# A change to a kernel

A Trainium2 kernel in raw Bass. Each change is traced through the code before it is run; then its result is given, and at the end why.

## The inputs

From the reference program:

~~~python
D_MODEL = 1024
BATCH = 1
SEQ = 512
DEPTH = 2
CHUNK = 64
N_A_LAYERS = DEPTH // 2
N_B_LAYERS = DEPTH - N_A_LAYERS
GMLP_BLOCK = 128
GMLP_WIDTH = D_MODEL
GMLP_GROUPS = 8
GMLP_GROUP_DIM = GMLP_WIDTH // GMLP_GROUPS
ATTN_HEADS = 16
HEAD_DIM = D_MODEL // ATTN_HEADS
LEFT_CHUNKS = 8
BAND_CHUNKS = LEFT_CHUNKS + 1
BAND = BAND_CHUNKS * CHUNK
REL_CLIP = 256
FFN_HIDDEN = 4 * D_MODEL
RMS_EPS = 1e-6
LN_EPS = 1e-5
NEG_INF = -1e30
DEPTH_2 = 1
Q_BLOCK = 128
ROPE_THETA = 10000.0
EPS = 1e-6
GN_EPS = 1e-5
NEG_BIG = -1e30
A_HEADS = 8
A_HEAD_DIM = 64
IDX_HEADS = 8
IDX_DIM = 64
TOPK_MAX = 256
A_WIDTH = A_HEADS * A_HEAD_DIM
R_HEADS = 4
R_QK_DIM = 128
R_V_DIM = 256
R_WIDTH = R_HEADS * R_V_DIM
D_FF = 2816
PLE_DIM = 256
IN_WIDTH = sum(IN_SPLITS)
_drawn_inputs = setup_inputs
def setup_inputs(seed=0):
    out = dict(first_inputs(seed))
    for name, value in second_inputs(seed + 1).items():
        if name != "x":
            out[name + "_2"] = value
    return out
def setup_inputs(seed=0):
    import zlib
    import numpy as np
    out = dict(_drawn_inputs(seed))
    spreads = {}
    factors = {'a_ln_b': 6.324,
     'ffn1_norm_2': 8.0,
     'mix_norm_2': 4.918,
     'ret_gn_2': 8.0,
     'ffn2_norm_2': 8.0,
     'ple_norm_2': 64.0,
     'p_2': 3.166,
     'w_ple_gate_2': 4.689,
     'w_ple_proj_2': 3.167}
    for name, (base, spread) in spreads.items():
        noise = np.random.default_rng([zlib.crc32(name.encode()), seed]).standard_normal(out[name].shape)
        drawn = base * np.exp(spread * noise) if base else spread * noise
        out[name] = __import__('jax').numpy.asarray(drawn.astype(out[name].dtype))
    for name, factor in factors.items():
        out[name] = (out[name] * factor).astype(out[name].dtype)
    return out
~~~

## The kernel

This version passes the check below. Parts that the changes do not touch are left out, as marked.

~~~python
from contextlib import ExitStack, contextmanager
import concourse.bass as bass
from concourse import mybir
F32 = mybir.dt.float32
F32R = mybir.dt.float32r
I32 = mybir.dt.int32
ALU = mybir.AluOpType
ACT = mybir.ActivationFunctionType
AX = mybir.AxisListType.X
P = 128
SEQ = 512
D = 1024
DT = D // P
TT = SEQ // P
SLOTS = 4
UNIT = DT * P
CH = 64
HD = 64
FFN_A = 4096 // P
FFN_B = 2816 // P
NEG = -1e30
TAKEN = -3e38
TWO_PI = 6.283185307179586
# ... lines 24 to 26 left out
PI_DOWN = 3.1415925
ROUND = 12582912.0
# ... lines 29 to 31 left out
def groups_of(tiles):
    return [min(DT, tiles - g) for g in range(0, tiles, DT)]
PRODUCTS = (("gmlp_v", 8), ("gmlp_u", 8), ("gmlp_out", 8), ("ffn_a0", 2 * FFN_A),
# ... lines 35 to 38 left out
FIRST = {name: sum(n for _, n in PRODUCTS[:k]) for k, (name, _) in enumerate(PRODUCTS)}
UNITS = sum(n for _, n in PRODUCTS)
def weight_plan():
    full = UNIT
    last = groups_of(FFN_B)[-1] * P
    wide_b = 2 * FFN_B + 8 * (len(groups_of(FFN_B)) - 1)
    plan = [((FIRST["ffn_b1"] + wide_b) // 4, [full] * 4), (2, [last] * 4),
            ((FIRST["merge"] - FIRST["mix_heads"]) // 4, [full] * 4), (1, [full] * 3),
            (8, [full // 2, full, full, full]),
            ((8 + wide_b) // 4, [full] * 4), (2, [last] * 4),
            (4, [full, full // 4] * 2)]
    assert sum(n * len(c) for n, c in plan) == UNITS
    return plan
class Count:
    def __init__(self, sem, n=0):
        self.sem, self.n, self.terms = sem, n, []
    def now(self, back=0):
        value = self.n - back
        for i, per in self.terms:
            if per:
                value = i * per + value
        return value
    def next(self, k=1):
        self.n += k
        return self.now()
@contextmanager
def loop(eng, times, counts):
    counts = [(c, per) for c, per in counts if per]
    starts = [c.n for c, _ in counts]
    with eng.Fori(0, times) as i:
        for c, per in counts:
            c.terms.append((i, per))
        yield i
    for (c, per), start in zip(counts, starts):
        assert c.n - start == per, (c.sem, c.n - start, per)
        c.terms.pop()
        c.n = start + times * per
def program(nc, xT, weights, gains, cols, lng, lnb, bs, wsT, rel, pos, ident_d, decay, pT, out):
    with ExitStack() as ctx:
        def at(name, kb, shape, dt=F32):
            return nc.alloc_sbuf_tensor_at(name, shape, dt, offset=16512 + int(kb * 1024))
        H = at("H", 0, [P, DT, SEQ])
        M = at("M", 16, [P, DT, SEQ])
        VT = at("VT", 16, [P, TT, D])
        MGL = at("MGL", 16, [P, DT, SEQ], F32R)
        XH = at("XH", 32, [P, DT, SEQ], F32R)
        XL = at("XL", 48, [P, DT, SEQ], F32R)
        BIAS = at("BIAS", 32, [P, 16, SEQ])
        HH = at("HH", 64, [P, DT, SEQ], F32R)
        HL = at("HL", 80, [P, DT, SEQ], F32R)
        LNG = at("LNG", 64, [P, D])
        LNB = at("LNB", 68, [P, D])
        BS = at("BS", 72, [P, DT, P])
        WST = at("WST", 76, [P, DT, P])
        AQIQ = at("AQIQ", 64, [P, 8, SEQ])
        AK = at("AK", 80, [P, SEQ])
        IK = at("IK", 82, [P, SEQ])
        AVW = at("AVW", 84, [P, TT, P])
        SC = at("SC", 86, [P, 1280])
        MK = at("MK", 91, [P, 1280])
        DECAY = at("DECAY", 64, [P, 4, SEQ])
        YN = at("YN", 72, [P, TT, 256])
        RAW = at("RAW", 96, [P, SLOTS, UNIT])
        WH = at("WH", 112, [P, SLOTS, UNIT], F32R)
        WL = at("WL", 128, [P, SLOTS, UNIT], F32R)
        R1 = at("R1", 144, [P, DT, SEQ])
        MGH = at("MGH", 144, [P, DT, SEQ], F32R)
        PTH = at("PTH", 144, [P, 2, SEQ], F32R)
        PTL = at("PTL", 148, [P, 2, SEQ], F32R)
        PRAW = at("PRAW", 152, [P, 2, SEQ])
        R2 = at("R2", 160, [P, DT, SEQ])
        YAH = at("YAH", 160, [P, 4, SEQ], F32R)
        YAL = at("YAL", 168, [P, 4, SEQ], F32R)
        T = at("T", 176, [P, 4, SEQ])
        SS = at("SS", 184, [P, SEQ])
        RI = at("RI", 186, [P, SEQ])
        PB = at("PB", 188, [P, 3, SEQ])
        PTB = at("PTB", 194, [P, 2, SEQ])
        ROT = at("ROT", 188, [P, 4, SEQ])
        VP = at("VP", 198, [P, 2, TT, P])
        KR = at("KR", 198, [P, SEQ])
        POS = at("POS", 200, [P, SEQ], I32)
        IDENT = at("IDENT", 202, [P, P])
        ONES = at("ONES", 202.5, [P, P])
        GAIN = at("GAIN", 203, [P, 15 * DT])
        COL = at("COL", 203.5, [P, 8])
        RT = at("RT", 203.5625, [P, 8])
        NM = at("NM", 203.625, [P, 4])
        SUM = at("SUM", 203.6875, [P, 4])
        REC = at("REC", 203.75, [P, 4])
        TOP = at("TOP", 203.8125, [P, 8])
        BN = at("BN", 204, [P, TT, 2, 6])
        MV = at("MV", 204.25, [P, TT, 2])
        SD = at("SD", 204.3125, [P, 4])
        RSD = at("RSD", 204.375, [P, 4])
        QP, KP = T[:, 0:2, :], T[:, 2:4, :]
        COS64, SIN64, COS128, SIN128 = (ROT[:, n, :] for n in range(4))
        PS = ctx.enter_context(nc.psum_tensor("PS", [P, 8, SEQ], F32))
        def sem(name):
            return ctx.enter_context(nc.semaphore(name))
        landed = [sem(f"weights_landed{n}") for n in range(SLOTS)]
        high_split = sem("weights_high_split")
        weights_split = sem("weights_split")
        units_done = sem("units_done")
        evacuated = sem("evacuated")
# ... lines 144 to 169 left out
        def gain(g, t):
            return GAIN[:, g * DT + t:g * DT + t + 1]
        def col(c):
            return COL[:, c:c + 1]
        def n_of(t):
            return P * (t + 1)
        def off(t):
            return P * (t * (t + 1) // 2)
        block = ctx.enter_context(nc.Block())
        @block.sync
        def _(sp):
            split = Count(weights_split)
            u = column = 0
            for times, widths in weight_plan():
                per = sum(widths)
                def body(i):
                    c = column
                    for s, w in enumerate(widths):
                        slot = (u + s) % SLOTS
                        sp.wait_ge(weights_split, split.next())
                        src = weights[:, c:c + w] if i is None else weights[:, bass.ds(i * per + c, w)]
                        sp.dma_start(RAW[:, slot, 0:w], src).then_inc(landed[slot], 16)
                        c += w
                if times == 1:
# ... lines 194 to 201 left out
        def _(pool):
# ... lines 203 to 209 left out
            for times, widths in weight_plan():
                def body():
                    for s, w in enumerate(widths):
                        slot = (u + s) % SLOTS
                        pool.wait_ge(landed[slot], land[slot].next(16))
                        pool.wait_ge(units_done, done.next())
                        raw = RAW[:, slot, 0:w]
                        nc.gpsimd.tensor_tensor(WH[:, slot, 0:w], raw, ONES[:, 0:1].to_broadcast([P, w]),
                                                ALU.mult).then_inc(high_split, 1)
                        pool.wait_ge(high_split, high.next())
                        nc.gpsimd.tensor_tensor(WL[:, slot, 0:w], raw, WH[:, slot, 0:w].bitcast(F32),
                                                ALU.subtract).then_inc(weights_split, 1)
                n = len(widths)
                if times == 1:
# ... lines 224 to 229 left out
        def _(pe):
# ... lines 231 to 235 left out
            st, sr, pr, pt = Count(staged), Count(s_read), Count(p_ready), Count(pt_ready)
            def product(tiles, xh, xl, ready=None):
                slot = split.n % SLOTS
                pe.wait_ge(weights_split, split.next())
                pe.wait_ge(evacuated, bank.next())
                for k in range(tiles):
                    if ready is not None:
                        pe.wait_ge(ready.sem, ready.now(back=tiles - 1 - k))
                    w = slice(k * P, k * P + P)
                    nc.tensor.matmul(PS[:, slot, :], WH[:, slot, w], xh[:, k, :], start=(k == 0), stop=False)
                    nc.tensor.matmul(PS[:, slot, :], WH[:, slot, w], xl[:, k, :], start=False, stop=False)
                    last = nc.tensor.matmul(PS[:, slot, :], WL[:, slot, w], xh[:, k, :],
                                            start=False, stop=(k == tiles - 1))
                last.then_inc(units_done, 1)
            def together(*units):
                first = split.n
                deepest = max(tiles for tiles, *_ in units)
                for k in range(deepest):
                    for s, (tiles, xh, xl, ready) in enumerate(units):
                        slot = (first + s) % SLOTS
                        kk = k - (deepest - tiles)
                        if k == 0:
                            pe.wait_ge(weights_split, split.next())
                            pe.wait_ge(evacuated, bank.next())
                        if kk < 0:
                            continue
                        if all(ready is not before for *_, before in units[:s]):
                            pe.wait_ge(ready.sem, ready.now(back=tiles - 1 - kk))
                        w = slice(kk * P, kk * P + P)
                        nc.tensor.matmul(PS[:, slot, :], WH[:, slot, w], xh[:, kk, :], start=(kk == 0), stop=False)
                        nc.tensor.matmul(PS[:, slot, :], WH[:, slot, w], xl[:, kk, :], start=False, stop=False)
                        last = nc.tensor.matmul(PS[:, slot, :], WL[:, slot, w], xh[:, kk, :],
                                                start=False, stop=(kk == tiles - 1))
                        if kk == tiles - 1:
                            last.then_inc(units_done, 1)
            def products(xh, xl, ready=None):
                if ready is not None:
                    together(*[(DT, xh, xl, ready)] * 4)
                    for s in range(4):
                        product(DT, xh, xl)
                else:
                    with loop(pe, 2, [(split, 4), (bank, 4)]):
                        for s in range(4):
                            product(DT, xh, xl)
            def products_token_major(ready=None):
                with loop(pe, 2, [(split, 4), (bank, 4)]):
                    first = split.n
                    for q in range(4):
                        slot = split.n % SLOTS
                        pe.wait_ge(weights_split, split.next())
                        if q == 0:
                            pe.wait_ge(evacuated, bank.next(4))
                        for kk in range(2):
                            k = 2 * q + kk
                            if ready is not None:
                                pe.wait_ge(ready.sem, ready.now(back=DT - 1 - k))
                            w = slice(kk * SEQ, kk * SEQ + SEQ)
                            for j in range(TT):
                                tok = slice(j * P, j * P + P)
                                for n, (x, wt) in enumerate(((XH, WH), (XL, WH), (XH, WL))):
                                    last = nc.tensor.matmul(PS[:, (first + j) % SLOTS, :], x[:, k, tok],
                                                            wt[:, slot, w], start=(k == 0 and n == 0),
                                                            stop=(k == DT - 1 and n == 2))
                        last.then_inc(units_done, 1)
            def stat(token_major=False):
                pe.wait_ge(ss_ready, ss.next(DT))
                if token_major:
                    for j in range(TT):
                        nc.tensor.matmul(PS[:, 5, j:j + 1], SS[:, j * P:j * P + P], ONES[:, 0:1],
                                         start=True, stop=True)
                nc.tensor.matmul(PS[:, 4, :], ONES[:], SS[:], start=True, stop=True).then_inc(stat_ready, 1)
            def ffn(tiles, gated):
                sizes = groups_of(tiles)
                ups = 2 if gated else 1
                def group(size, first=False):
                    if first:
                        together(*[(DT, XH, XL, xr)] * 4)
                    with loop(pe, size * ups // 4 - first, [(split, 4), (bank, 4)]):
                        for s in range(4):
                            product(DT, XH, XL)
                    hr.next(size)
                    together(*[(size, HH, HL, hr)] * 4)
                    for s in range(4):
                        product(size, HH, HL)
                per = 8 * ups + 8
                group(DT, first=True)
                with loop(pe, len(sizes) - 2, [(split, per), (bank, per), (hr, DT)]):
                    group(DT)
                group(sizes[-1])
            def attention(rounds, k_of, v_of):
                pe.wait_ge(evacuated, bank.now() + SLOTS)
                with loop(pe, rounds, [(st, 2), (sr, 16), (pr, 16), (pt, 16), (hr, 2)]):
                    sr0, pr0, pt0 = sr.n, pr.n, pt.n
                    def scores(n):
                        a, hh, t = n // 8, n // 4 % 2, n % 4
                        if n % 8 == 0:
                            pe.wait_ge(staged, st.next())
                        if n >= 2:
                            sr.n = sr0 + n - 1
                            pe.wait_ge(s_read, sr.now())
                        r = slice(hh * HD, hh * HD + HD)
                        nc.tensor.matmul(PS[:, 4 + n % 2, 0:n_of(t)], QP[r, a, t * P:t * P + P],
                                         k_of(a)[r, 0:n_of(t)], start=True, stop=True).then_inc(s_done, 1)
                    def transposes(n):
                        pr.n = pr0 + n + 1
                        pe.wait_ge(p_ready, pr.now())
                        if n >= 2:
                            pt.n = pt0 + n - 1
                            pe.wait_ge(pt_ready, pt.now())
                        for k in range(n % 4 + 1):
                            last = nc.tensor.transpose(PS[:, 6 + n % 2, k * P:k * P + P],
                                                       PB[:, n % 3, k * P:k * P + P], IDENT[:])
                        last.then_inc(t_done, 1)
                    def values(n):
                        a, hh, t = n // 8, n // 4 % 2, n % 4
                        pt.n = pt0 + n + 1
                        pe.wait_ge(pt_ready, pt.now())
                        if n == 0:
                            pe.wait_ge(h_ready, hr.now())
                        for k in range(t + 1):
                            last = nc.tensor.matmul(PS[hh * HD:hh * HD + HD, a, t * P:t * P + P],
                                                    v_of(a, hh, k), PTB[:, n % 2, k * P:k * P + P],
                                                    start=(k == 0), stop=(k == t))
                        last.then_inc(pv_done, 1)
# ... lines 360 to 364 left out
                        if n >= 3:
                            values(n - 3)
                    sr.n = sr0 + 16
                    hr.next(2)
            pe.wait_ge(in_const, 48)
            pe.wait_ge(ones_set, 1)
            stat(token_major=True)
            xr.next(DT)
            products_token_major(xr)
            products(XH, XL)
            pe.wait_ge(in_gmlp, 64)
            pe.wait_ge(v_normed, 1)
            for g in range(DT):
                if g >= 4:
                    pe.wait_ge(gate_read, g - 3)
                for n in range(TT):
                    last = nc.tensor.matmul(PS[:, 4 + g % 4, n * P:n * P + P], VT[:, n, g * P:g * P + P],
                                            WST[:, g, :], start=True, stop=True)
                last.then_inc(gate_done, 1)
            xr.next(DT)
            products(XH, XL, xr)
            stat()
            stat()
            xr.next(DT)
            ffn(FFN_A, False)
            stat()
            stat(token_major=True)
            xr.next(DT)
            products_token_major(xr)
            products(XH, XL)
            hr.next(DT)
            products(HH, HL, hr)
            attention(4, lambda a: KP[:, a, :], lambda a, hh, k: VP[:, a, k, hh * HD:hh * HD + HD])
            pe.wait_ge(h_ready, hr.now())
            products(HH, HL)
            stat()
            stat()
            xr.next(DT)
            ffn(FFN_A, False)
            stat()
            stat()
            xr.next(DT)
            ffn(FFN_B, True)
            stat(token_major=True)
            xr.next(DT)
            products(XH, XL, xr)
            for s in range(3):
                product(DT, XH, XL)
            pe.wait_ge(evacuated, bank.now() + SLOTS)
            for j in range(TT):
                last = nc.tensor.transpose(PS[:, 4, j * P:j * P + P], T[:, 0, j * P:j * P + P], IDENT[:])
            last.then_inc(avw_done, 1)
            pe.wait_ge(index_ready, 1)
            for n in range(32):
# ... lines 419 to 422 left out
                nc.tensor.matmul(PS[:, 4 + n % 4, 0:n_of(t)], AQIQ[r, 4 + h // 2, t * P:t * P + P],
                                 IK[r, 0:n_of(t)], start=True, stop=True).then_inc(index_done, 1)
            products(XH, XL)
            products_token_major()
            attention(2, lambda a: AK[:, :], lambda a, hh, k: AVW[:, k, 0:HD])
            kr, sp_, ny, cp = Count(ret_k), Count(ret_p), Count(ret_n), Count(ret_c)
            with loop(pe, 4, [(kr, 1), (sp_, 4), (ny, 4)]) as h:
                pe.wait_ge(ret_k, kr.next())
                for k in range(TT):
                    nc.tensor.matmul(PS[:, 4 + k, 0:SEQ - k * P], KR[:, k * P:k * P + P],
                                     R1[:, bass.ds(2 * h, 1), k * P:SEQ], start=True, stop=True).then_inc(ret_s, 1)
                for t in range(TT):
                    pe.wait_ge(ret_p, sp_.next())
# ... lines 436 to 447 left out
            products(XH, XL)
            pe.wait_ge(h_ready, hr.now())
            hr.next(DT)
            with loop(pe, 8, [(split, 4), (bank, 4)]):
                product(4, YAH, YAL)
                product(DT, XH, XL)
                product(DT, HH, HL, hr)
                product(DT, XH, XL)
            hr.next(DT)
            products(MGH, MGL, hr)
            stat()
            xr.next(DT)
            ffn(FFN_B, True)
            stat()
            xr.next(DT)
            hr.next(2)
            together((DT, XH, XL, xr), (2, PTH, PTL, hr), (DT, XH, XL, xr), (2, PTH, PTL, hr))
            with loop(pe, 3, [(split, 4), (bank, 4)]):
                for s in range(2):
                    product(DT, XH, XL)
                    product(2, PTH, PTL)
            stat()
        @block.scalar
        def _(act):
            S = nc.scalar
# ... lines 473 to 480 left out
            def passed():
                act.sem_inc(act_go, 1)
            def square(src):
                if sq.n >= 2:
                    act.wait_ge(ss_ready, sq.now(back=1))
                S.activation(T[:, sq.n % 2, :], src, ACT.Square).then_inc(sq_ready, 1)
                sq.next()
            def pre_norm(gs, free, ready):
                for t in range(DT):
                    act.wait_ge(ready.sem, ready.next())
                    square(H[:, t, :])
                    if t == 0:
                        act.wait_ge(units_done, free + SLOTS)
                    for g, dst in gs:
                        S.activation(dst[:, t, :], H[:, t, :], ACT.Copy, scale=gain(g, t)).then_inc(xh_ready, 1)
            def branch_squares(first):
                ev.n = SLOTS + first
                for t in range(DT):
                    act.wait_ge(evacuated, ev.next())
                    square(M[:, t, :])
            def stat(token_major=False):
                act.wait_ge(stat_ready, sr.next())
                if token_major:
                    S.activation(RT[:, 0:4], PS[:, 5, 0:4], ACT.Sqrt, bias=col(C_EPS6), scale=1.0 / D)\
                     .then_inc(root_ready, 1)
                S.activation(RI[:], PS[:, 4, :], ACT.Sqrt, bias=col(C_EPS6), scale=1.0 / D).then_inc(root_ready, 1)
            def ffn(first, tiles, gated):
                sizes = groups_of(tiles)
                ev.n = SLOTS + first
                def up_plain(n):
                    with loop(act, n // 4, [(ev, 4), (me, 4)]) as i:
                        for s in range(4):
                            act.wait_ge(evacuated, ev.next())
                            S.activation(T[:, 1, :], T[:, 0, :], ACT.Square).then_inc(act_self, 1)
                            act.wait_ge(act_self, me.next())
                            passed()
                            S.activation(HH[:, bass.ds(i * 4 + s, 1), :], T[:, 1:2, :], ACT.Copy)\
                             .then_inc(act_out, 1)
                def up_gated(n):
                    with loop(act, n // 2, [(ev, 4), (ta, 2)]) as i:
                        for s in range(2):
                            act.wait_ge(evacuated, ev.next())
                            S.activation(T[:, 1, :], T[:, 0, :], ACT.Silu).then_inc(act_out, 1)
                            ev.next()
                            act.wait_ge(to_act, ta.next())
                            passed()
                            S.activation(HH[:, bass.ds(i * 2 + s, 1), :], T[:, 2:3, :], ACT.Copy)\
                             .then_inc(act_out, 1)
                up, ups = (up_gated, 2) if gated else (up_plain, 1)
                with loop(act, len(sizes) - 1, [(ev, DT * ups + DT), (ta, DT if gated else 0),
                                                (me, 0 if gated else DT)]):
                    up(DT)
                    ev.next(DT)
                up(sizes[-1])
            def attention(rounds, stage, oh):
                with loop(act, rounds, [(mx, 16), (td, 16), (pv, 16)]) as i:
                    stage(i)
                    mx0, td0, pv0 = mx.n, td.n, pv.n
                    for n in range(18):
                        if n < 16:
                            t = n % 4
                            mx.n = mx0 + n + 1
                            act.wait_ge(max_done, mx.now())
                            p = PB[:, n % 3, 0:n_of(t)]
                            S.activation(p, p, ACT.Exp, bias=NM[:, t:t + 1],
                                         accum_out=SUM[:, t:t + 1]).then_inc(exp_done, 1)
                        if n >= 2:
                            c = n - 2
                            td.n = td0 + c + 1
                            act.wait_ge(t_done, td.now())
                            if c >= 2:
                                pv.n = pv0 + c - 1
                                act.wait_ge(pv_done, pv.now())
                            S.activation(PTB[:, c % 2, 0:n_of(c % 4)], PS[:, 6 + c % 2, 0:n_of(c % 4)],
                                         ACT.Copy).then_inc(pt_ready, 1)
                        if n in (11, 17):
                            a = (n - 11) // 6
                            pv.n = pv0 + 8 * a + 8
                            act.wait_ge(pv_done, pv.now())
                            passed()
                            S.activation(oh[:, bass.ds(i * 2 + a, 1), :], PS[:, a:a + 1, :], ACT.Copy)\
# ... lines 562 to 564 left out
            for t in range(DT):
                square(H[:, t, :])
                S.activation(XH[:, t, :], H[:, t, :], ACT.Copy, scale=gain(G_MIX0, t)).then_inc(xh_ready, 1)
            stat(token_major=True)
            for j in range(2 * TT):
# ... lines 570 to 577 left out
            for g in range(DT):
                act.wait_ge(to_act, ta.next())
                S.activation(XH[:, g, :], T[:, g % 2, :], ACT.Copy).then_inc(xh_ready, 1)
            branch_squares(FIRST["gmlp_out"])
            stat()
# ... lines 583 to 588 left out
            stat(token_major=True)
            act.wait_ge(units_done, FIRST["att_q"] + SLOTS)
            for h in range(0, 16, 2):
                act.dma_start(BIAS[:, h:h + 2, :], rel[:, h:h + 2, :]).then_inc(in_bias, 16)
            act.wait_ge(evacuated, FIRST["att_out"] + SLOTS)
            def stage_pairs(i):
                for a in range(2):
                    f = bass.ds(i * 2 + a, 1)
                    S.activation(QP[:, a:a + 1, :], R1[:, f, :], ACT.Copy)
                    S.activation(KP[:, a:a + 1, :], R2[:, f, :], ACT.Copy)
                    S.activation(VP[:, a, :, :], VT[:, :, bass.ds(i * 256 + a * P, P)], ACT.Copy)\
                     .then_inc(staged, 1)
# ... lines 601 to 617 left out
            def swap_halves(half):
                for b in range(0, P, half):
                    o = b + half if b // half % 2 == 0 else b - half
                    last = S.activation(T[o:o + half, 1, :], T[b:b + half, 0, :], ACT.Copy)
                last.then_inc(act_out, 1)
# ... lines 623 to 642 left out
            def stage_q(i):
                for a in range(2):
                    S.activation(QP[:, a:a + 1, :], AQIQ[:, bass.ds(i * 2 + a, 1), :], ACT.Copy)\
                     .then_inc(staged, 1)
# ... lines 647 to 657 left out
            for f in range(DT):
                act.wait_ge(evacuated, ev.next())
                S.activation(T[:, 1, :], T[:, 0, :], ACT.Silu).then_inc(act_out, 1)
                act.wait_ge(to_act, ta.next())
                S.activation(HH[:, f, :], T[:, 2, :], ACT.Copy).then_inc(act_out, 1)
            with loop(act, 8, [(ev, 4), (ta, 1)]) as f:
                for s in range(2):
# ... lines 665 to 668 left out
                S.activation(MGH[:, bass.ds(f, 1), :], T[:, 3:4, :], ACT.Copy).then_inc(act_out, 1)
            pre_norm([(G_B_FFN2, XH)], FIRST["mix_out"], ev)
            stat()
            ffn(FIRST["ffn_b2"], FFN_B, True)
            act.dma_start(PRAW[:], pT).then_inc(in_p, 16)
            pre_norm([(G_B_PLE, XH)], FIRST["ple"] - DT, hn)
            stat()
            act.wait_ge(in_p, 16)
            for k in range(2):
                S.activation(PTH[:, k, :], PRAW[:, k, :], ACT.Copy).then_inc(act_out, 1)
            ev.n = SLOTS + FIRST["ple"]
            for t in range(DT):
                act.wait_ge(evacuated, ev.next())
                S.activation(T[:, 3, :], T[:, 2, :], ACT.Sigmoid).then_inc(act_out, 1)
                ev.next()
                act.wait_ge(residual, hn.next())
                square(H[:, t, :])
# ... lines 686 to 691 left out
        def _(dve):
            dve.sem_inc(evacuated, SLOTS)
            V = nc.vector
# ... lines 695 to 699 left out
            def link(ins):
                ins.then_inc(dve_self, 1)
                dve.wait_ge(dve_self, me.next())
            def passed():
                dve.sem_inc(dve_go, 1)
            def unit():
                slot = done.n % SLOTS
                dve.wait_ge(units_done, done.next())
                return PS[:, slot, :]
            def add_square(first):
                if not first:
                    dve.wait_ge(ss_ready, ss.now())
                slot = sq.n % 2
                dve.wait_ge(sq_ready, sq.next())
                if first:
                    V.tensor_copy(SS[:], T[:, slot, :]).then_inc(ss_ready, 1)
                else:
                    V.tensor_tensor(SS[:], SS[:], T[:, slot, :], ALU.add).then_inc(ss_ready, 1)
                ss.next()
            def pre_tile(t, gs):
                add_square(t == 0)
                for g, dh, dl, ready in gs:
                    dve.wait_ge(xh_ready, xh.next())
                    V.scalar_tensor_tensor(dl[:, t, :], H[:, t, :], gain(g, t), dh[:, t, :].bitcast(F32),
                                           ALU.mult, ALU.subtract).then_inc(ready, 1)
            def rinv(token_major=False):
                if token_major:
                    dve.wait_ge(root_ready, rr.next())
                    V.reciprocal(RT[:, 4:8], RT[:, 0:4]).then_inc(ri_ready, 1)
                    ri.next()
                dve.wait_ge(root_ready, rr.next())
                V.reciprocal(RI[:], RI[:]).then_inc(ri_ready, 1)
                dve.wait_ge(ri_ready, ri.next())
            def x_parts(g):
                return [(g, XH, XL, x_ready)]
            def post_and_pre(g_out, gs):
                for t in range(DT + 1):
                    if t < DT:
                        z = T[:, 2 + t % 2, :]
                        link(V.tensor_tensor(z, M[:, t, :], RI[:], ALU.mult))
                        V.scalar_tensor_tensor(H[:, t, :], z, gain(g_out, t), H[:, t, :],
                                               ALU.mult, ALU.add).then_inc(residual, 1)
                    if t:
                        pre_tile(t - 1, gs)
            def branch(added):
                for t in range(DT):
                    src = unit()
                    if added:
                        V.tensor_tensor(M[:, t, :], src, M[:, t, :], ALU.add).then_inc(evacuated, 1)
                    else:
                        V.tensor_copy(M[:, t, :], src).then_inc(evacuated, 1)
                    add_square(t == 0)
            def ffn(tiles, gated, tail):
                sizes = groups_of(tiles)
                def low(i, n, s, src):
                    dve.wait_ge(act_out, ao.next())
                    f = bass.ds(i * n + s, 1)
                    V.tensor_tensor(HL[:, f, :], T[:, src:src + 1, :], HH[:, f, :].bitcast(F32),
                                    ALU.subtract).then_inc(h_ready, 1)
                def up_plain(n):
                    with loop(dve, n // 4, [(done, 4), (ao, 4)]) as i:
                        for s in range(4):
                            src = unit()
                            V.scalar_tensor_tensor(T[:, 0, :], src, 0.0, RI[:], ALU.max, ALU.mult)\
                             .then_inc(evacuated, 1)
                            low(i, 4, s, 1)
                def up_gated(n):
                    with loop(dve, n // 2, [(done, 4), (ao, 4)]) as i:
                        for s in range(2):
                            src = unit()
                            V.tensor_tensor(T[:, 0, :], src, RI[:], ALU.mult).then_inc(evacuated, 1)
                            src = unit()
                            V.tensor_tensor(T[:, 3, :], src, RI[:], ALU.mult).then_inc(evacuated, 1)
                            dve.wait_ge(evacuated, done.now())
                            dve.wait_ge(act_out, ao.next())
                            V.tensor_tensor(T[:, 2, :], T[:, 3, :], T[:, 1, :], ALU.mult).then_inc(to_act, 1)
                            low(i, 2, s, 2)
                up, ups = (up_gated, 2) if gated else (up_plain, 1)
                V.memset(M[:], 0.0).then_inc(dve_self, 1)
                dve.wait_ge(dve_self, me.next())
                with loop(dve, len(sizes) - 1, [(done, DT * ups + DT), (ao, DT * ups)]):
                    up(DT)
                    with loop(dve, 2, [(done, 4)]) as i:
                        for s in range(4):
                            slot = done.n % SLOTS
                            unit()
                            f = bass.ds(i * 4 + s, 1)
                            V.tensor_tensor(M[:, f, :], PS[:, slot:slot + 1, :], M[:, f, :], ALU.add)\
                             .then_inc(evacuated, 1)
                up(sizes[-1])
                tail()
            def half_step(gs):
                for t in range(DT + 1):
                    if t < DT:
                        src = unit()
                        z = T[:, 2 + t % 2, :]
                        V.tensor_tensor(z, src, M[:, t, :], ALU.add).then_inc(evacuated, 1)
                        dve.wait_ge(evacuated, done.now())
                        V.scalar_tensor_tensor(H[:, t, :], z, 0.5, H[:, t, :], ALU.mult, ALU.add)\
                         .then_inc(residual, 1)
                    if t:
                        pre_tile(t - 1, gs)
# ... lines 802 to 886 left out
            def token_major(half, to):
                first = done.n
                dve.wait_ge(units_done, done.next(4))
                for j in range(TT):
                    V.tensor_scalar(VT[:, j, half * SEQ:half * SEQ + SEQ], PS[:, (first + j) % SLOTS, :],
                                    RT[:, 4 + j:5 + j], None, ALU.mult).then_inc(evacuated, 1)
# ... lines 893 to 909 left out
            def add_bias(i, n, dst, src):
                a, hh, t = n // 8, n // 4 % 2, n % 4
                b = BIAS[:, bass.ds(i * 4 + 2 * a + hh, 1), SEQ - n_of(t):SEQ]
                return V.tensor_tensor(dst.rearrange("p (a n) -> p a n", a=1),
                                       src.rearrange("p (a n) -> p a n", a=1), b, ALU.add)
# ... lines 915 to 943 left out
            def rotate(dst, cos, sin, scale, between=None):
                V.tensor_tensor(T[:, 0, :], unit(), RI[:], ALU.mult).then_inc(evacuated, 1)
                dve.wait_ge(evacuated, done.now())
                V.scalar_tensor_tensor(T[:, 2, :], T[:, 0, :], scale, cos, ALU.mult, ALU.mult)
                if between:
                    between()
                dve.wait_ge(act_out, ao.next())
                link(V.scalar_tensor_tensor(T[:, 3, :], T[:, 1, :], scale, sin, ALU.mult, ALU.mult))
                last = V.tensor_tensor(dst, T[:, 2:3, :], T[:, 3:4, :], ALU.add)
                last.then_inc(dve_self, 1)
                me.next()
# ... lines 955 to 965 left out
            for n in range(32):
# ... lines 967 to 970 left out
                if h == 0:
                    V.tensor_scalar(s, T[:, n % 2, 0:n_of(t)], w, None, ALU.mult).then_inc(index_added, 1)
                else:
                    dve.wait_ge(index_added, n)
# ... lines 975 to 977 left out
            for t in range(TT):
                s = SC[:, off(t):off(t) + n_of(t)]
                link(V.memset(s[0:CH, n_of(t) - CH:n_of(t)], NEG))
                if t:
                    link(V.tensor_copy(MK[:, off(t):off(t) + n_of(t)], s))
            def take(first, rounds):
                for r in range(first, first + rounds):
                    t = 1 + r // 16
                    work = MK[:, off(t):off(t) + n_of(t)]
                    link(V.max(TOP[:], work))
                    link(V.match_replace(work, TOP[:], work, TAKEN))
# ... lines 989 to 1002 left out
            def add_mask(i, n, dst, src):
                t = n % 4
                return V.tensor_tensor(dst, src, MK[:, off(t):off(t) + n_of(t)], ALU.add)
# ... lines 1006 to 1051 left out
                if t < DT:
                    V.tensor_tensor(H[:, t, :], unit(), H[:, t, :], ALU.add).then_inc(evacuated, 1)
                if t:
                    pre_tile(t - 1, x_parts(G_B_FFN2))
            rinv()
            ffn(FFN_B, True, lambda: half_step(x_parts(G_B_PLE)))
            rinv()
            for k in range(2):
                dve.wait_ge(act_out, ao.next())
                V.tensor_tensor(PTL[:, k, :], PRAW[:, k, :], PTH[:, k, :].bitcast(F32), ALU.subtract)\
                 .then_inc(h_ready, 1)
            for t in range(DT):
                V.tensor_tensor(T[:, 2, :], unit(), RI[:], ALU.mult).then_inc(evacuated, 1)
                src = unit()
                dve.wait_ge(act_out, ao.next())
                V.tensor_tensor(T[:, 2, :], src, T[:, 3, :], ALU.mult).then_inc(evacuated, 1)
                dve.wait_ge(evacuated, done.now())
                V.tensor_tensor(H[:, t, :], H[:, t, :], T[:, 2, :], ALU.add).then_inc(residual, 1)
                add_square(t == 0)
# ... lines 1071 to 1074 left out
INPUTS = ("xT", "weights", "gains", "cols", "lng", "lnb", "bs", "wsT", "rel", "pos", "ident", "decay", "pT")
def lay_out(i):
    import numpy as np
    f32 = np.float32
    def tiles(a):
        return a.reshape(-1, P, a.shape[-1]).transpose(1, 0, 2)
    parts = []
    def unit(w):
        parts.append(tiles(w).reshape(P, -1))
    def columns(w, f):
        unit(w[:, f * P:f * P + P])
    def feature_major(w):
        for f in range(w.shape[1] // P):
            columns(w, f)
    def token_major(w):
        for half in range(2):
            for q in range(4):
                unit(w[q * 2 * P:(q + 1) * 2 * P, half * SEQ:half * SEQ + SEQ])
    def down(w, first, size):
        for f in range(DT):
            columns(w[first:first + size], f)
    def ffn_a(up, low):
        for g in range(0, up.shape[1], D):
            feature_major(up[:, g:g + D])
            down(low, g, D)
    def ffn_b(gate, up, low):
        first = 0
        for size in groups_of(FFN_B):
            for f in range(size):
                columns(gate[:, first:first + size * P], f)
                columns(up[:, first:first + size * P], f)
            down(low, first, size * P)
            first += size * P
# ... lines 1108 to 1151 left out
    for half, inv, sign in ((32, C_INV64, C_SIGN64), (64, C_INV128, C_SIGN128)):
        freq = np.power(f32(10000.0), -np.arange(half, dtype=f32) / f32(half))
        cols[:, inv] = np.tile(freq, P // half)
# ... lines 1155 to 1169 left out
def kernel(**inputs):
# ... lines 1171 to 1176 left out
    for name in INPUTS:
        a = np.ascontiguousarray(laid[name])
        arrays["in_" + name] = a
        ap = nc.dram_tensor("in_" + name, a.shape, mybir.dt.from_np(a.dtype), kind="ExternalInput").ap()
        args.append(ap)
    out = nc.dram_tensor("out_0", (P, DT, SEQ), F32, kind="ExternalOutput").ap()
# ... lines 1183 to 1187 left out
~~~

## The check

Each version is built for the chip and then run in the instruction-level simulator with its race detector on. The run must end, and the outputs must be finite and agree with the reference within bounds. A version can fail by a data race, a semaphore race, a deadlock, NaN or inf, wrong values, a read of memory that it has not written, or a refusal by the build. The simulator fills memory that was never written with NaN and refuses most reads of bytes that still belong to an earlier tile. The race detector takes semaphore waits and drains, with what follows from them, as order. Queue order serves between TensorE's matmuls and transposes, except in the row-tile case below; on another engine it does not order a compute instruction's write after an earlier compute instruction's read, whatever the distance. It also counts as data races, when nothing orders them, two engines on one PSUM bank and 32-partition quadrant, reads included; two matmuls from different row tiles of one tiling mode into one bank and quadrant; and two Pool instructions in which different Q7 cores both read or both write the same 16 partitions, the cores being counted from each operand's start partition. A wait on an engine's compute instruction covers its earlier compute instructions. Most reads of SBUF or PSUM bytes last written under another tensor's name are refused, padding included.

## Change 1, to the kernel above

~~~diff
--- before.py
+++ after.py
@@ -247,10 +247,12 @@
                     last = nc.tensor.matmul(PS[:, slot, :], WL[:, slot, w], xh[:, k, :],
                                             start=False, stop=(k == tiles - 1))
                 last.then_inc(units_done, 1)
-            def together(*units):
+            def together(*units, before_last=None):
                 first = split.n
                 deepest = max(tiles for tiles, *_ in units)
                 for k in range(deepest):
+                    if k == deepest - 1 and before_last:
+                        before_last()
                     for s, (tiles, xh, xl, ready) in enumerate(units):
                         slot = (first + s) % SLOTS
                         kk = k - (deepest - tiles)
@@ -268,35 +270,43 @@
                                                 start=False, stop=(kk == tiles - 1))
                         if kk == tiles - 1:
                             last.then_inc(units_done, 1)
-            def products(xh, xl, ready=None):
+            def products(xh, xl, ready=None, before_last=None):
                 if ready is not None:
-                    together(*[(DT, xh, xl, ready)] * 4)
-                    for s in range(4):
+                    together(*[(DT, xh, xl, ready)] * 3, before_last=before_last)
+                    for s in range(5):
                         product(DT, xh, xl)
                 else:
                     with loop(pe, 2, [(split, 4), (bank, 4)]):
                         for s in range(4):
                             product(DT, xh, xl)
-            def products_token_major(ready=None):
-                with loop(pe, 2, [(split, 4), (bank, 4)]):
-                    first = split.n
-                    for q in range(4):
-                        slot = split.n % SLOTS
-                        pe.wait_ge(weights_split, split.next())
-                        if q == 0:
-                            pe.wait_ge(evacuated, bank.next(4))
-                        for kk in range(2):
-                            k = 2 * q + kk
-                            if ready is not None:
-                                pe.wait_ge(ready.sem, ready.now(back=DT - 1 - k))
-                            w = slice(kk * SEQ, kk * SEQ + SEQ)
-                            for j in range(TT):
-                                tok = slice(j * P, j * P + P)
-                                for n, (x, wt) in enumerate(((XH, WH), (XL, WH), (XH, WL))):
-                                    last = nc.tensor.matmul(PS[:, (first + j) % SLOTS, :], x[:, k, tok],
-                                                            wt[:, slot, w], start=(k == 0 and n == 0),
-                                                            stop=(k == DT - 1 and n == 2))
-                        last.then_inc(units_done, 1)
+            def token_major_half(ready=None, before_last=None):
+                first = split.n
+                for q in range(4):
+                    slot = split.n % SLOTS
+                    pe.wait_ge(weights_split, split.next())
+                    if q == 0:
+                        pe.wait_ge(evacuated, bank.next(4))
+                    for kk in range(2):
+                        k = 2 * q + kk
+                        if k == DT - 1 and before_last:
+                            before_last()
+                        if ready is not None:
+                            pe.wait_ge(ready.sem, ready.now(back=DT - 1 - k))
+                        w = slice(kk * SEQ, kk * SEQ + SEQ)
+                        for j in range(TT):
+                            tok = slice(j * P, j * P + P)
+                            for n, (x, wt) in enumerate(((XH, WH), (XL, WH), (XH, WL))):
+                                last = nc.tensor.matmul(PS[:, (first + j) % SLOTS, :], x[:, k, tok],
+                                                        wt[:, slot, w], start=(k == 0 and n == 0),
+                                                        stop=(k == DT - 1 and n == 2))
+                    last.then_inc(units_done, 1)
+            def products_token_major(ready=None, before_last=None):
+                if ready is not None:
+                    token_major_half(ready, before_last)
+                    token_major_half()
+                else:
+                    with loop(pe, 2, [(split, 4), (bank, 4)]):
+                        token_major_half()
             def stat(token_major=False):
                 pe.wait_ge(ss_ready, ss.next(DT))
                 if token_major:
@@ -309,13 +319,14 @@
                 ups = 2 if gated else 1
                 def group(size, first=False):
                     if first:
-                        together(*[(DT, XH, XL, xr)] * 4)
+                        together(*[(DT, XH, XL, xr)] * 3, before_last=stat)
+                        product(DT, XH, XL)
                     with loop(pe, size * ups // 4 - first, [(split, 4), (bank, 4)]):
                         for s in range(4):
                             product(DT, XH, XL)
                     hr.next(size)
-                    together(*[(size, HH, HL, hr)] * 4)
-                    for s in range(4):
+                    together(*[(size, HH, HL, hr)] * 2)
+                    for s in range(6):
                         product(size, HH, HL)
                 per = 8 * ups + 8
                 group(DT, first=True)
@@ -368,9 +379,8 @@
                     hr.next(2)
             pe.wait_ge(in_const, 48)
             pe.wait_ge(ones_set, 1)
-            stat(token_major=True)
             xr.next(DT)
-            products_token_major(xr)
+            products_token_major(xr, lambda: stat(token_major=True))
             products(XH, XL)
             pe.wait_ge(in_gmlp, 64)
             pe.wait_ge(v_normed, 1)
@@ -384,13 +394,11 @@
             xr.next(DT)
             products(XH, XL, xr)
             stat()
-            stat()
             xr.next(DT)
             ffn(FFN_A, False)
             stat()
-            stat(token_major=True)
             xr.next(DT)
-            products_token_major(xr)
+            products_token_major(xr, lambda: stat(token_major=True))
             products(XH, XL)
             hr.next(DT)
             products(HH, HL, hr)
@@ -398,16 +406,13 @@
             pe.wait_ge(h_ready, hr.now())
             products(HH, HL)
             stat()
-            stat()
             xr.next(DT)
             ffn(FFN_A, False)
             stat()
-            stat()
             xr.next(DT)
             ffn(FFN_B, True)
-            stat(token_major=True)
             xr.next(DT)
-            products(XH, XL, xr)
+            products(XH, XL, xr, lambda: stat(token_major=True))
             for s in range(3):
                 product(DT, XH, XL)
             pe.wait_ge(evacuated, bank.now() + SLOTS)
@@ -455,13 +460,11 @@
                 product(DT, XH, XL)
             hr.next(DT)
             products(MGH, MGL, hr)
-            stat()
             xr.next(DT)
             ffn(FFN_B, True)
-            stat()
             xr.next(DT)
             hr.next(2)
-            together((DT, XH, XL, xr), (2, PTH, PTL, hr), (DT, XH, XL, xr), (2, PTH, PTL, hr))
+            together((DT, XH, XL, xr), (2, PTH, PTL, hr), (DT, XH, XL, xr), (2, PTH, PTL, hr), before_last=stat)
             with loop(pe, 3, [(split, 4), (bank, 4)]):
                 for s in range(2):
                     product(DT, XH, XL)
@@ -672,10 +675,10 @@
             ffn(FIRST["ffn_b2"], FFN_B, True)
             act.dma_start(PRAW[:], pT).then_inc(in_p, 16)
             pre_norm([(G_B_PLE, XH)], FIRST["ple"] - DT, hn)
-            stat()
             act.wait_ge(in_p, 16)
             for k in range(2):
                 S.activation(PTH[:, k, :], PRAW[:, k, :], ACT.Copy).then_inc(act_out, 1)
+            stat()
             ev.n = SLOTS + FIRST["ple"]
             for t in range(DT):
                 act.wait_ge(evacuated, ev.next())
@@ -1055,11 +1058,11 @@
                     pre_tile(t - 1, x_parts(G_B_FFN2))
             rinv()
             ffn(FFN_B, True, lambda: half_step(x_parts(G_B_PLE)))
-            rinv()
             for k in range(2):
                 dve.wait_ge(act_out, ao.next())
                 V.tensor_tensor(PTL[:, k, :], PRAW[:, k, :], PTH[:, k, :].bitcast(F32), ALU.subtract)\
                  .then_inc(h_ready, 1)
+            rinv()
             for t in range(DT):
                 V.tensor_tensor(T[:, 2, :], unit(), RI[:], ALU.mult).then_inc(evacuated, 1)
                 src = unit()
~~~

### Trace

**Step 1. The hunks in order.**
1. `together` takes `before_last`, called once at `k == deepest - 1`, before any matmul of that `k`.
2. `products` with `ready` becomes 3 interleaved units and 5 plain ones. `products_token_major` is split into `token_major_half`; with `ready` it runs two unrolled halves, the second without `ready`. Banks 0-3; `weights_split`, `evacuated`, `units_done`.
3. `ffn.group`: the first ups are 3 together with `stat` inside, plus one `product`; downs are 2 together and 6 plain.
4. PE main stream: eight `stat` calls that stood before products move into the following products. They touch banks 4 and 5, `ss_ready` and `stat_ready`.
5. The last `together` (PLE) gets `before_last=stat`.
6. ACT: PLE `stat()` moves behind the two `PTH` copies (`act_out`).
7. DVE: PLE `rinv()` moves behind the two `PTL` writes (`h_ready`).

**Step 2. Do the counts still add up?** `products` with `ready` runs 3 + 5 = 8 units, as before. The FFN_A first group runs 3 + 1, then `loop(pe, 8*1//4 - 1 = 1, ...)` of 4, which is 8 ups; downs are 2 + 6 = 8. For FFN_B the sizes are 8, 8, 6. The first group is 4 plus 3 trips of 4 = 16 ups. The middle group is 4 trips, and the last is 12//4 = 3 trips and 8 downs. The middle group sits in `loop(..., [(split, per), (bank, per), (hr, DT)])` with per 16 + 8 = 24, and its body advances `split` by 16 + 2 + 6 = 24, so the assert holds. `ss` advances only in the first group, outside that loop, so it needs no term there. In the unrolled token-major halves `split` moves 4 and `bank` moves 4 by `bank.next(4)`; the loop form keeps its (4, 4).

Slots come from `(first + s) % SLOTS` and then `split.n % SLOTS`. With `first` a multiple of 4 they run 0,1,2 | 3,0,1,2,3 for `products`, and 0,1 | 2,3,0,1,2,3 for downs. Order and widths match the weight stream.

**Step 3. Can a narrower `together` hang?** Its k = 0 waits ask for three (or two) weights and banks instead of four, a smaller demand. The following `product(DT, XH, XL)` has no `ready` wait, but at k = 7 unit 0 waited `ready.now(back=0)`, the full count, on the same queue. The last FFN_B down has size 6: kk = 0..5 with backs 5..0, so the full `hr` is reached too. Units still finish in index order (0, 1, 2 inside the last k, then 3), so `units_done` values name the same units for Pool, ACT and DVE.

**Step 4. Can `stat` inside the last k deadlock?** It waits `pe.wait_ge(ss_ready, ss.next(DT))`, after the PE has already waited for seven `x_ready`. `pre_tile` on DVE first runs `add_square`, which increments `ss_ready`, then the XL subtraction, which increments `x_ready`. So the eighth `ss_ready` depends on the seventh XL and on ACT's square of tile 7, never on `stat`. ACT in `pre_norm` waits for `residual` or `evacuated`, for `units_done` at `free + SLOTS` on tile 0, and for `ss_ready` of a previous square. The residuals come from `half_step` or `post_and_pre`, fed by units already issued before this `together`.

`post_and_pre` needs RI of the branch. That branch `stat()` remains as its own call before the ffn, for example after `products(XH, XL, xr)` of gmlp_out. The removed one is the second of each pair. For mix_out there is one `stat` only, and DVE's printed loop takes `unit()` and `pre_tile(t - 1, ...)` with no RI, then `rinv()`. That fits.

The new dependency is that DVE must make XL 0..6 before it waits on `root_ready`. The printed B tail (`pre_tile`, then `rinv`) satisfies it. The opening norm and the first-half calls on DVE lie in left-out lines; nothing printed contradicts the same order, and no guess is made about them.

**Step 5. PLE, where the order matters most.** `together((DT, XH...), (2, PTH...), ...)` has deepest 8. For the 2-tile units kk = k - 6, so at k = 6 unit 1 waits `h_ready` with back 1, before `stat` at k = 7. With the old DVE order, `rinv()` would hold PTL back while the PE waited for PTL: a cycle. The diff moves `rinv()` below the PTL loop. PTL waits `act_out` from the PTH copies, and ACT now issues those before `stat()`. The chain is: ACT pre_norm, `in_p`, PTH 0 and 1; DVE half_step, PTL 0 and 1, `rinv`; PE k = 6, `stat`, k = 7; ACT Sqrt; DVE reciprocal. No edge goes backward. Units 1 and 3 share `hr`, and unit 3 is behind unit 1's wait on the same queue. Closed by the moved lines on both engines.

**Step 6. Does the PTH/PTL move lose an order?** PTH and PRAW lie on MGH (144). The PE read MGH in mix_out; ACT has since waited on `evacuated` throughout the ffn for units after mix_out, so those reads are covered. PRAW is read by ACT after `in_p`, and DVE's read follows `act_out`. PTL is written only by DVE. None of them uses RI, so `rinv` gave no data to those lines. DVE's next writes to `T[:, 2, :]` and SS still come after `rinv`, whose `root_ready` follows the PE's `ss_ready` wait.

**Step 7. Banks 4 and 5 and the open groups.** While `stat` runs, groups in banks 0-3 are open. The Trainium skill says that `first_mm` clears bits over one 2 KiB bank and the quadrants written; banks 4 and 5 are others, so the partial sums survive. ACT reads banks 4 and 5 while the PE writes 0-3: no shared bank. Later PE writes to 4-7 must follow that read. The gate waits `v_normed` and the attentions and the AVW transposes wait `bank.now() + SLOTS` evacuations; DVE scales those units by RI or RT only after `root_ready`. The next `stat` waits for squares added after `rinv`. In the printed code each is ordered through semaphores.

**Step 8. What did the early `stat` order for others?** The new early matmuls (k = 0..6) start before all squares are summed. They read XH and XL tiles behind `x_ready`, and DVE took `xh_ready` before that. They write banks behind `evacuated`. SS is rewritten by `V.tensor_copy(SS[:], ...)` only in the next `add_square(True)`, after `rinv`, hence after the PE read. RI is overwritten by ACT after `stat_ready`, which follows the eighth `add_square`; DVE's last use of the old RI is earlier in that queue and covered by the wait. The `V.memset(M[:], 0.0)` over MGL's bytes follows `rinv`, so it follows a `stat` issued behind mix_out's matmuls; matmuls complete in program order, as the Trainium skill states.

**Step 9. Legality and names.** `stat` is a plain function with a default, so `before_last=stat` calls `stat()`. The lambdas set `token_major=True` where ACT and DVE expect RT. `together(*units, before_last=None)` is valid Python. No new operand shape or dtype appears; the stationary and moving forms are those of the old calls. No buffer grows.

**Step 10. Weighing.** No fault was followed to a failure. The riskiest new access is `stat` behind `h_ready` in PLE, closed by ACT's `stat()` after PTH and DVE's `rinv()` after PTL. What remains is a hidden DVE order at the opening norm that could wait on the root before its XL tiles. The forecast is that the run ends with correct values.

Verdict before the run: it passes the check (chance of passing: 88 in 100).

### Result

The version passed the check.

## Why change 1 passed

A near version deadlocked:

~~~text
DeadlockException: Deadlock detected!
simulate(): machine quiescent with 48 timeline(s) still parked — deadlock:
  core 0 I-10024: parked on SemWait { wait: SyncWait { sync_type: semaphore, id: 126, ant_name: Some("stat_ready"), wait_mode: sem_ge_imm, wait_value: Some(12), wait_reg: None }, receive_overhead_ns: 8 }
  core 0 I-13353: parked on SemWait { wait: SyncWait { sync_type: semaphore, id: 127, ant_name: Some("root_ready"), wait_mode: sem_ge_imm, wait_value: Some(15), wait_reg: None }, receive_overhead_ns: 7 }
[cut]
~~~

From that version to this one:

~~~diff
--- before.py
+++ after.py
@@ -676,8 +676,8 @@
             act.dma_start(PRAW[:], pT).then_inc(in_p, 16)
             pre_norm([(G_B_PLE, XH)], FIRST["ple"] - DT, hn)
-            stat()
             act.wait_ge(in_p, 16)
             for k in range(2):
                 S.activation(PTH[:, k, :], PRAW[:, k, :], ACT.Copy).then_inc(act_out, 1)
+            stat()
             ev.n = SLOTS + FIRST["ple"]
             for t in range(DT):
@@ -1059,9 +1059,9 @@
             rinv()
             ffn(FFN_B, True, lambda: half_step(x_parts(G_B_PLE)))
-            rinv()
             for k in range(2):
                 dve.wait_ge(act_out, ao.next())
                 V.tensor_tensor(PTL[:, k, :], PRAW[:, k, :], PTH[:, k, :].bitcast(F32), ALU.subtract)\
                  .then_inc(h_ready, 1)
+            rinv()
             for t in range(DT):
                 V.tensor_tensor(T[:, 2, :], unit(), RI[:], ALU.mult).then_inc(evacuated, 1)
~~~

The riskiest place is the PLE product. `together(..., before_last=stat)` calls `stat` at k = 7, but the two-tile units begin at `kk = k - (deepest - tiles)` = 0 when k = 6. There PE waits for `h_ready` with back 1, so the first PTL tile must exist before `stat` can be issued; the second is awaited at k = 7, after `stat`.

This version makes them first. ACT writes both PTH tiles before its `stat()`, and DVE writes both PTL tiles before `rinv()`. PE passes k = 6, issues `stat`, ACT takes the root, and DVE takes the reciprocal.

The near version kept the old order on both engines. Counted in PE order, the PLE statistic is the twelfth; with three token-major roots its root is the fifteenth. That matches the parked waits: `stat_ready` 12 is ACT's `stat()` ahead of the PTH copies, and `root_ready` 15 is DVE's `rinv()` ahead of the PTL writes. PE's own line is cut; it is likely parked on `h_ready`. Either old order alone would close the cycle by the code; neither was run alone.

In the earlier passing kernel PE's separate `stat()` stood before that `together`, so the old order was safe there.

The deciding rule comes from the code and the message: a wait parked on an in-order queue holds every later instruction that its own signal needs.

On a chip. No chip run of this version is shown, and a pass in the simulator leaves that open.

The trace in hindsight. The forecast was right, and step 5 decided it: it found that `h_ready` is awaited at k = 6, one turn before `stat`, and named both moved lines. Steps 4 and 10 left open the DVE order at the opening norm and the first half, which rests on left-out lines; the pass settles that those orders do not hang. Step 7 also leans on partly printed code for the readers of banks 4 to 7, and the simulator run raised no conflict there.

To carry over. When a statistic is moved inside an interleaved product, list every operand tile the product waits for before that point, and check on each producing engine that those tiles are issued ahead of its wait for the statistic.
